# A change to a kernel

A Trainium2 kernel in raw Bass. Each change is traced through the code before it is run; then its result is given, and at the end why.

## The inputs

From the reference program:

~~~python
D_MODEL = 1024
BATCH = 1
SEQ = 256
DEPTH = 1
DEC_BATCH = 8
DEC_SEQ = 8
PAST_LEN = 2048
PAGE_SIZE = 128
D_CONF = D_MODEL
CONF_KERNEL = 31
D_SSM = D_MODEL
SSM_HEAD_DIM = 64
SSM_HEADS = D_SSM // SSM_HEAD_DIM
SSM_GROUPS = 2
SSM_HPG = SSM_HEADS // SSM_GROUPS
SSM_STATE = 128
SSM_CONV = 4
SSD_CHUNK = 128
XBC_DIM = D_SSM + 2 * SSM_GROUPS * SSM_STATE
D_MIX = D_CONF + D_SSM
IN_COLS = 2 * D_CONF + D_SSM + XBC_DIM + SSM_HEADS
MOE_GROUPS = 4
EXPERTS_PER_GROUP = 8
N_EXPERTS = MOE_GROUPS * EXPERTS_PER_GROUP
TOP_K_INNER = 2
D_EXPERT = D_MODEL // 2
EPS = 1e-6
kernel_name = 'hymba_conformer_ssd_hmoe_step'
~~~

The reference program's inputs, by name, type and shape:

~~~text
x_prompt: float32 [1, 256, 1024]
x_sample: float32 [8, 8, 1024]
state_conf_conv: float32 [1, 8, 30, 1024]
state_ssm_conv: float32 [1, 8, 3, 1536]
state_ssm: float32 [1, 8, 16, 64, 128]
ln_mix: float32 [1, 1024]
w_in: float32 [1, 1024, 4624]
conf_dw_w: float32 [1, 31, 1024]
conf_dw_b: float32 [1, 1024]
conf_ln_g: float32 [1, 1024]
conf_ln_b: float32 [1, 1024]
ssm_conv_w: float32 [1, 4, 1536]
ssm_conv_b: float32 [1, 1536]
ssm_dt_bias: float32 [1, 16]
ssm_a_log: float32 [1, 16]
ssm_d: float32 [1, 16]
ssm_norm_g: float32 [1, 1024]
w_out: float32 [1, 2048, 1024]
ln_ffn: float32 [1, 1024]
router_group_w: float32 [1, 1024, 4]
router_group_b: float32 [1, 4]
router_expert_w: float32 [1, 4, 1024, 8]
router_expert_b: float32 [1, 4, 8]
expert_w_gate: float32 [1, 32, 1024, 512]
expert_w_up: float32 [1, 32, 1024, 512]
expert_w_down: float32 [1, 32, 512, 1024]
ln_final: float32 [1024]
~~~

## The kernel

This version passes the check below. Parts that the changes do not touch are left out, as marked.

~~~python
from contextlib import ExitStack
import concourse.bass as bass
from concourse import mybir
ALU = mybir.AluOpType
ACT = mybir.ActivationFunctionType
AX = mybir.AxisListType
F32 = mybir.dt.float32
I32 = mybir.dt.int32
P = 128
D = 1024
KD = D // P
TP = 256
NB, TB = 8, 8
TS = NB * TB
T = TP + TS
TILES = [(0, 128), (128, 128), (256, 64)]
# ... lines 17 to 32 left out
CAP = 64
# ... lines 34 to 37 left out
UNIT = 4096
UNITS = ["ub0", "ua0", "ub1", "ua1", "x0", "x1", "x2", "z0", "z1", "o0", "o1", "o2", "o3"]
# ... lines 40 to 47 left out
EXPERT = expert_units()
E_AT = {unit: j for j, unit in enumerate(EXPERT)}
# ... lines 50 to 52 left out
def bank_jobs():
    jobs = [(("xt", r, q), "dve") for r in range(3) for q in range(2)]
    for half in range(2):
        for c0 in (4 * half, 4 * half + 2):
            jobs += [(("in", b, c), "act") for b in "ba" for c in (c0, c0 + 1)]
            if c0 == 0:
                jobs += [(("par",), "act"), (("spar",), "act")]
                jobs += [(("cst", h, q), "act") for h in range(2) for q in range(2)]
        if half == 0:
            jobs += [(("in", "dt", 0), "act")]
        else:
            jobs += [(("dtT",), "act")]
    for c in range(XC_N):
        jobs += [(("in", "x", c), "act")]
        if c == 1:
            jobs += [(("us", q), "act") for q in range(2)]
# ... lines 69 to 73 left out
    jobs += z(0) + z(1)
    jobs += [(("xs", q), "act") for q in range(3)]
    jobs += z(2) + [(("mean4",), "act")] + z(3) + [(("mean",), "dve")] + z(4)
    jobs += scan_a(0)[0:2] + z(5) + scan_a(0)[2:] + z(6) + [(("var4",), "act")] + scan_a(1) + [(("eb", q), "act") for q in range(2)]
    jobs += [(("var",), "act")] + z(7)
    jobs += [((kind, 0, q), "act") for kind in ("yd", "st") for q in range(2)]
    jobs += [(("xT2",), "dve"), (("bc2",), "dve"), (("ac2",), "act"), (("seg2",), "act")]
    jobs += [(("eb2", g), "act") for g in range(G)]
    jobs += [(("hpT", q), "act") for q in range(2)] + [(("st", 1, q), "dve") for q in range(2)]
    jobs += [(("yo", q), "dve") for q in range(2)] + [(("yd", 1, q), "dve") for q in range(2)]
    jobs += [(("yds", g), "dve") for g in range(G)]
    for b in STATE_ORDER:
        jobs += [(("h0T", b, 0), "act"), (("h0T", b, 1), "dve")]
    jobs += [(("yos",), "dve"), (("yoT",), "dve")]
    for c in range(2):
        jobs += [(("sts", c, q), "dve") for q in range(2)]
    jobs += [((name,), "act") for name in ("rms4", "rms14", "rms", "rms1")]
    for c in range(2, NC):
        jobs += [(("sts", c, q), "dve") for q in range(2)]
    jobs += [(("out", 0, q), "dve") for q in range(2)] + [(("out", 1, 0), "dve")]
# ... lines 94 to 100 stand in the diff
N_CONV = J[("ac", 0)]
# ... lines 102 to 110 stand in the diff
    until.update({name: len(JOBS) for name in OUT_JOBS})
    until[("mean",)] = J[("seg", 0, 2)]
    banks, prev, last, held, own = [], [], {}, {}, {}
    b = -1
    for n, (name, _) in enumerate(JOBS):
# ... lines 116 to 133 left out
def moe_jobs():
    tokens = lambda i: [("tokens", (i, h), "xgt", 2 * i + h + 1) for h in range(2)]
    down = lambda i: [("down", 2 * i + j, "yo", 2 * i + j + 1) for j in range(2)]
    jobs = tokens(0)
    for i in range(NE // 2):
        jobs += [("gate", 2 * i + j, "hid", 2 * i + j + 1) for j in range(2)]
        jobs += tokens(i + 1) if i + 1 < NE // 2 else []
        jobs += down(i - 1) if i else []
        jobs += [("hidden", i, "hidt", i + 1)]
    return jobs + down(NE // 2 - 1)
MOE_JOBS = moe_jobs()
M = {(kind, at): n for n, (kind, at, _, _) in enumerate(MOE_JOBS)}
RANK = {}
for _who in ("act", "dve"):
    for _i, _n in enumerate([n for n, (_, who) in enumerate(JOBS) if who == _who]):
        RANK[_n] = _i
def build(nc, A, O):
    hn_dram = nc.dram_tensor("hn_scratch", (T, D), F32).ap()
    with ExitStack() as ctx:
        def sb(name, shape, dt=F32):
            return ctx.enter_context(nc.sbuf_tensor(name, shape, dt))
        sems = {}
        def S(name):
            if name not in sems:
                sems[name] = ctx.enter_context(nc.semaphore("s_" + name))
            return sems[name]
        bank = [ctx.enter_context(nc.psum_tensor(f"bank{i}", [P, 512], F32)) for i in range(8)]
        ring = sb("ring", [P, R, UNIT])
        xv = sb("x_v_y", [P, 3 * D + 2 * NC * T])
        xtf, vy = xv[:, 0:3 * D], xv[:, 3 * D:]
        xt = xtf.rearrange("p (r d) -> p r d", r=3)
        ra = sb("region_a", [P, NC * U_W + KD * T])
# ... lines 166 to 176 left out
        tri, later, before, ones = (masks[:, P * i:P * i + P] for i in range(4))
# ... lines 178 to 182 left out
        lnmix = sb("lnmix", [P, KD])
        lnffn = sb("lnffn", [P, KD])
# ... lines 185 to 196 left out
        ht = ra[:, NC * U_W:].rearrange("p (k t) -> p k t", k=KD)
# ... lines 198 to 206 left out
        wdt = xtf[:, 2304:2304 + KD * H].rearrange("p (k h) -> p k h", k=KD)
# ... lines 208 to 237 left out
        h2t = ra[:, 0:KD * T].rearrange("p (k t) -> p k t", k=KD)
        hn = vy[:, 0:3 * D].rearrange("p (r d) -> p r d", r=3)
        xgt = zf[:, 0:D].rearrange("p (k s) -> p k s", k=KD)
        xgt_more = zf[:, 0:512].rearrange("p (k s) -> p k s", k=KD)
        hidt = xcx[:, 4096:4608].rearrange("p (k s) -> p k s", k=4)
        hidt_more = xcx[:, 4096:4352].rearrange("p (k s) -> p k s", k=4)
        own_half = [slice(CAP * b, CAP * b + CAP) for b in range(2)]
        sil = [ra[own_half[b], UNIT:UNIT + 512] for b in range(2)]
        hid = [ra[own_half[b], UNIT + 512:UNIT + 1024] for b in range(2)]
        yo = zf[:, D:2 * D]
        yo_more = [zf[0:CAP, 512:1024], zf[0:CAP, 2048:2560]]
        wr = zf[:, 2048:2048 + KD * 36].rearrange("p (k n) -> p k n", k=KD)
# ... lines 250 to 253 left out
        at = [UNIT]
        def moe(n):
            at[0] += n
            assert at[0] <= NC * U_W + KD * T
            return ra[:, at[0] - n:at[0]]
# ... lines 259 to 263 left out
        og, sg4, t4 = (r3(moe(3 * NG)) for _ in range(3))
        le, o1, o2, s8, t8 = (r3(moe(3 * EG)) for _ in range(5))
        t32 = r3(moe(3 * NE))
        at[0] = UNIT + 1024
        cols = moe(3 * 16).rearrange("p (n r) -> p n r", r=3)
        val = moe(2 * 3 * 2 * NE).rearrange("p (o u c e) -> p o u c e", o=2, u=3, c=2)
        osel, osel_more = (zf[:, c0:c0 + 2 * 3 * CAP].rearrange("p (o u s) -> p o u s", o=2, u=3)
                           for c0 in (D + 2 * 3 * NE, 0))
        first = zf[:, 2048:2048 + 3 * P].rearrange("p (u s) -> p u s", u=3)
# ... lines 273 to 281 left out
        gcur = [moe(1).bitcast(I32) for _ in range(2)]
        mcount = moe(1).bitcast(I32)
        wait_word = moe(6)
        tokno = moe(T)
        back = [masks[:, T * b:T * b + T] for b in range(2)]
        gat = moe(D)
# ... lines 288 to 299 stand in the diff
            return slice(TILES[r][0], TILES[r][0] + TILES[r][1])
        def bc(ap, shape):
            return ap.to_broadcast(shape)
        def wait(eng, sem, value):
            if isinstance(value, int) and value <= 0:
                return
            eng.wait_ge(sem, value)
        def wait_apart(eng, sem, value):
            eng.wait_ge(S("ident"), 1)
            eng.wait_ge(sem, value)
        filled = S("filled")
        free = {"act": S("act_read"), "dve": S("dve_read")}
        def take(pe, *name):
            n = J[name]
            if PREV[n] is not None:
                pe.wait_ge(free[JOBS[PREV[n]][1]], RANK[PREV[n]] + 1)
            return bank[BANK[n]]
        def got(eng, *name):
            eng.wait_ge(filled, J[name] + 1)
            return bank[BANK[J[name]]]
        def read_of(name):
            n = J[name]
            return free[JOBS[n][1]], RANK[n] + 1
        def after_read(eng, *name):
            eng.wait_ge(*read_of(name))
        ring_in = [S(f"ring_in{s}") for s in range(R)]
        def landed(eng, unit):
            n = UNITS.index(unit)
            eng.wait_ge(ring_in[n % R], 16 * (n // R + 1))
            return ring[:, n % R, :]
        mix_slot = [ring[:, (N_MIX + m) % R, :] for m in range(R)]
        e_slot = [xcx[:, 0:UNIT], mix_slot[2], mix_slot[0], mix_slot[3], rb[:, 0:UNIT], mix_slot[1], mix_slot[4],
                  mix_slot[5], ra[:, 0:UNIT], vy[:, D:D + UNIT], xv[:, 0:UNIT]]
        n_slot = len(e_slot)
        expert_in = [S(f"expert_in{s}") for s in range(n_slot)]
        def expert_landed(eng, m, e):
# ... lines 336 to 341 stand in the diff
            return e_slot[j % n_slot]
        ctx.enter_context(nc.allow_non_contiguous_dma(reason="small parameters and state rows"))
        block = ctx.enter_context(nc.Block())
        w_in = A["w_in"][0].rearrange("(p k) c -> p k c", k=KD)
        w_out = A["w_out"][0].rearrange("(c p) n -> p c n", p=P)
        def expert_src(m, e):
            w = [A["expert_w_gate"], A["expert_w_up"], A["expert_w_down"]][m % 3]
            v = w[0, e] if isinstance(e, int) else w[0, bass.ds(e, 1)].rearrange("e a b -> (e a) b")
            return v.rearrange("(p k) f -> p (k f)", p=P)
        @block.sync
        def _(sp_):
            def load_x(r, sem):
                t0, n = TILES[r]
                src = A["x_prompt"][0, t0:t0 + n, :] if r < 2 else A["x_sample"].rearrange("b t d -> (b t) d")
                sp_.dma_start(xt[0:n, r, :], src).then_inc(sem, 16)
# ... lines 357 to 362 left out
            def slot_free(n):
                if n >= R:
                    old = UNITS[n - R]
                    if old == "o3":
                        sp_.wait_ge(filled, J[("outs",)] + 1)
                    elif old[0] == "o":
                        sp_.wait_ge(S("wo_used"), int(old[1]) + 1)
                    else:
                        sp_.wait_ge(filled, J[last[old]] + 1)
            def load_unit(n):
                kind, i = UNITS[n][:-1], int(UNITS[n][-1])
                if kind == "o":
                    dst, src = ring[:, n % R, :].rearrange("p (c n) -> p c n", c=4), w_out[:, 4 * i:4 * i + 4, :]
                else:
                    c0 = col[kind] + 512 * i
                    dst, src = ring[:, n % R, :].rearrange("p (k c) -> p k c", k=KD), w_in[:, :, c0:c0 + 512]
# ... lines 379 to 394 left out
            def load_expert(j):
                sp_.dma_start(e_slot[j % n_slot], expert_src(*EXPERT[j])).then_inc(expert_in[j % n_slot], 16)
# ... lines 397 to 402 left out
            sp_.wait_ge(filled, J[("seg", 1, 3)] + 1)
# ... lines 404 to 411 left out
            sp_.wait_ge(filled, J[("yos",)] + 1)
# ... lines 413 to 417 left out
            load_expert(0)
            for c in range(NC):
                sp_.wait_ge(S("h0_new"), c + 1)
                sp_.dma_start(pair(O["new_ssm_sample"], c), h0[c]).then_inc(S(f"h0_out{c // 4}"), 16)
                if c == 1:
                    slot_free(N_MIX + 2)
                    load_expert(1)
                if c == 3:
                    sp_.wait_ge(S("h0_out0"), 64)
                    load_expert(2)
                if c == 4:
                    slot_free(N_MIX + 3)
                    load_expert(3)
            sp_.wait_ge(filled, J[("sts", NC - 1, 1)] + 1)
            load_x(2, S("x_again"))
            load_expert(4)
            sp_.wait_ge(S("h0_out1"), 64)
            load_expert(5)
# ... lines 436 to 452 stand in the diff
            sp_.wait_ge(S("gu_done"), 1)
            for j in (n_slot, n_slot + 1):
                load_half(j, 1, expert_in[j % n_slot])
            for j in range(n_slot + 2, len(EXPERT)):
                m, e = EXPERT[j - n_slot]
# ... lines 458 to 461 left out
                load_expert(j)
# ... lines 463 to 470 left out
            with sp_.If(over > CAP):
                sp_.wait_ge(S("dn_done"), NE)
                with sp_.Fori(0, MAXPASS - 1) as q:
                    with sp_.Fori(0, NE) as e:
                        sp_.wait_ge(S("sl_next"), q * NE + e + 1)
                        for m in range(3):
                            sp_.dma_start(ring[:, m, :], expert_src(m, e)).then_inc(S("sl_w"), 16)
            few = O["y_sample"].rearrange("b t d -> (b t) d")
            for r in range(2):
                for q in range(2):
                    sp_.wait_ge(S("y_final"), 1 + 2 * r + q)
                    sp_.dma_start(O["y_prompt"][0, TILES[r][0]:TILES[r][0] + P, 512 * q:512 * q + 512],
# ... lines 483 to 488 left out
        def _(pool):
            own = [0]
            def link(ins):
                own[0] += 1
                ins.then_inc(S("pool_own"), 1)
                pool.wait_ge(S("pool_own"), own[0])
# ... lines 495 to 503 left out
            sel = lambda o, pat, op, fill, base, cm: pool.affine_select(
                out=o, in_=o, compare_op=op, fill=fill, base=base, pattern=pat, channel_multiplier=cm)
            sel(ident[:, :], [[-1, P]], ALU.not_equal, 1.0, 0, 1).then_inc(S("ident"), 1)
            sel(tri[:, :], [[1, P]], ALU.is_ge, 0.0, 0, -1)
            sel(later[:, :], [[1, P]], ALU.is_ge, 1.0, 0, -1)
            sel(before[:, :], [[-1, P]], ALU.is_ge, 1.0, 0, 1)
            sel(trib[0:TS, :], [[1, TS]], ALU.is_ge, 0.0, 0, -1)
            link(sel(laterb[0:TS, :], [[-1, TS]], ALU.is_gt, 0.0, 0, 1))
            for m in (trib, laterb):
                v = m[0:TS, :].rearrange("p (b i) -> p b i", b=NB)
                link(sel(v, [[-TB, NB], [0, TB]], ALU.is_ge, 0.0, 0, 1))
                link(sel(v, [[TB, NB], [0, TB]], ALU.is_ge, 0.0, TB - 1, -1))
            link(sel(bmask[0:TS, :], [[-TB, NB]], ALU.is_ge, 0.0, 0, 1))
            link(sel(bmask[0:TS, :], [[TB, NB]], ALU.is_ge, 0.0, TB - 1, -1))
# ... lines 518 to 524 left out
            def gate(c):
                a_, s_ = uac[c % 2], sig[c % 4]
                after_read(pool, "in", "a", c)
# ... lines 528 to 531 left out
            def tap(k):
# ... lines 533 to 539 left out
                pool.wait_ge(filled, J[("us", 1)] + 1)
# ... lines 541 to 543 left out
            for c in range(NC):
                gate(c)
                for _ in range({1: 4, 3: 8, 5: 6}.get(c, 0)):
# ... lines 547 to 552 left out
            pool.wait_ge(filled, J[("in", "x", 3)] + 1)
# ... lines 554 to 557 left out
            pool.wait_ge(filled, J[("in", "x", 7)] + 1)
# ... lines 559 to 561 left out
            after_read(pool, "in", "x", XC_N - 1)
# ... lines 563 to 577 left out
            for r in range(2):
                pool.wait_ge(S("dte"), r + 1)
                after_read(pool, "xT", r, 1)
# ... lines 581 to 589 left out
            pool.dma_start(wr[:, :, 0:NG], A["router_group_w"][0].rearrange("(p k) n -> p k n", k=KD))\
                .then_inc(S("wr_in"), 16)
            for g in range(NG):
                pool.dma_start(wr[:, :, NG + EG * g:NG + EG * g + EG],
                               A["router_expert_w"][0, g].rearrange("(p k) n -> p k n", k=KD))\
# ... lines 595 to 601 left out
                      channel_multiplier=0, allow_small_or_imprecise_dtypes=True)
            pool.iota(desc4, [[-1, NG]], base=NG, channel_multiplier=0, allow_small_or_imprecise_dtypes=True)
            pool.iota(desc8, [[-1, EG]], base=EG, channel_multiplier=0, allow_small_or_imprecise_dtypes=True)
            pool.iota(tokid, [[P, 3]], base=-int(BIG), channel_multiplier=1, allow_small_or_imprecise_dtypes=True)
            pool.iota(tokno, [[1, T]], base=0, channel_multiplier=0, allow_small_or_imprecise_dtypes=True)
# ... lines 607 to 620 stand in the diff
            pool.wait_ge(S("gath"), 16 * (NE // 2 - 1))
            over = pool.value_load(mcount[0:1, 0:1], min_val=0, max_val=T)
            with pool.If(over > CAP):
                pool.wait_ge(S("xg_T"), NE)
                pool.memset(gat[0:CAP, :], 0.0).then_inc(S("sl_next"), 1)
                with pool.Fori(0, MAXPASS - 1) as q:
                    pool.wait_ge(S("sl_idx"), q + 1)
                    carry_wait(2)
                    with pool.Fori(0, NE) as e:
# ... lines 630 to 633 left out
                        pool.indirect_dma_start(gat[0:CAP, :], None, hn_dram[:, :],
# ... lines 635 to 640 left out
        def _(pe):
            pe.wait_ge(S("ident"), 1)
            for r, (t0, n) in enumerate(TILES):
                pe.wait_ge(S("xn"), r + 1)
                for q in range(2):
                    pt = take(pe, "xt", r, q)
                    for k in range(4):
                        ins = pe.transpose(pt[:, P * k:P * k + n], xt[0:n, r, 4 * q + k:D:KD], ident[0:n, 0:n])
                    ins.then_inc(filled, 1)
            pe.wait_ge(*read_of(("xt", 2, 1)))
            def project(name, unit, c):
                pt = take(pe, *name)
                if unit is None:
                    w, m = wdt, H
                else:
                    w, m = landed(pe, unit).rearrange("p (k c) -> p k c", k=KD)[:, :, P * c:P * c + P], P
                for k in range(KD):
                    ins = pe.matmul(pt[0:m, 0:T], w[:, k, :], ht[:, k, :], start=k == 0, stop=k == KD - 1)
                ins.then_inc(filled, 1)
            def parameters_T():
                pe.wait_ge(S("par_in"), 16 * 10)
                pt = take(pe, "par")
# ... lines 663 to 666 left out
                pt = take(pe, "spar")
# ... lines 668 to 671 left out
                for h in range(2):
                    for q in range(2):
                        pt = take(pe, "cst", h, q)
# ... lines 675 to 679 left out
            for half in range(2):
                for c0 in (4 * half, 4 * half + 2):
                    for b in "ba":
                        for c in (c0, c0 + 1):
                            project(("in", b, c), f"u{b}{half}", c % 4)
                    if c0 == 0:
# ... lines 686 to 689 left out
            after_read(pe, "in", "dt", 0)
            pt = take(pe, "dtT")
# ... lines 692 to 695 left out
            for c in range(XC_N):
                project(("in", "x", c), f"x{c // 4}", c % 4)
                if c == 1:
                    pe.wait_ge(S("glu"), NC)
                    for q in range(2):
                        pt = take(pe, "us", q)
# ... lines 702 to 704 left out
            def chunk_sums(name, chunks):
                pt = take(pe, name)
# ... lines 707 to 710 left out
            def total(name, quarters):
                after_read(pe, name + "4")
                pe.matmul(take(pe, name)[:, 0:T], ones[:, :], quarters, start=True, stop=True).then_inc(filled, 1)
            def z_tile(c):
                project(("in", "z", c), f"z{c // 4}", c % 4)
            def scan_x(r):
                tt = toks(r)
                for q in range(2):
                    pe.wait_ge(S("xact"), q + 1)
                    pt = take(pe, "xT", r, q)
# ... lines 721 to 866 left out
            for i in range(NB // 2):
                for b in STATE_ORDER[2 * i + 2:2 * i + 4]:
                    states_T(b)
                for g in range(G):
                    for j in range(2):
                        b = STATE_ORDER[2 * i + j]
                        after_read(pe, "h0T", b, g)
                        rows, c0 = TS * g + 32 * j, TS * b + 32 * j
                        ins = pe.matmul(yos[rows:rows + 32, :], cm[:, g, c0:c0 + 32],
# ... lines 876 to 878 left out
            def sample_rows_T():
                after_read(pe, "yos")
                pt = take(pe, "yoT")
# ... lines 882 to 884 left out
            def state_update(c):
# ... lines 886 to 888 left out
                for q in range(2):
                    rows = slice(TS * g + 32 * q, TS * g + 32 * q + 32)
                    pt = take(pe, "sts", c, q)
                    pe.matmul(pt[:, :].rearrange("p (b n) -> p b n", b=4), xw2[rows, P * (c % 4):P * (c % 4) + P],
                              bm[rows, :, :], start=True, stop=True).then_inc(filled, 1)
            ob = [take(pe, "out", r, q) for r in range(2) for q in range(2)] + [take(pe, "outs")]
# ... lines 895 to 927 left out
            def h2_T(r):
                n = TILES[r][1]
                pe.wait_ge(S("x2"), r + 1)
                for q in range(2):
                    pt = take(pe, "h2", r, q)
                    for k in range(4):
                        ins = pe.transpose(pt[:, P * k:P * k + n], xt[0:n, r, 4 * q + k:D:KD], ident[0:n, 0:n])
                    ins.then_inc(filled, 1)
            def logits(pt, r):
                t0, n = TILES[r]
                for k in range(KD):
                    if k % 4 == 0:
                        after_read(pe, "h2", r, k // 4)
                    ins = pe.matmul(pt[0:n, 36 * r:36 * r + 36], h2t[:, k, t0:t0 + n], wr[:, k, :],
                                    start=k == 0, stop=k == KD - 1)
# ... lines 943 to 949 left out
            pt = take(pe, "lg")
# ... lines 951 to 955 left out
            logits(take(pe, "lg2"), 2).then_inc(filled, 1)
            def residual(r, halves=range(2)):
                n = TILES[r][1]
                pe.wait_ge(S("x2"), r + 1)
                for q in halves:
                    dst = acc[2 * r + q][:, :] if r < 2 else acc[4][TS * q:TS * q + TS, :]
# ... lines 962 to 968 stand in the diff
                k = TILES[r][1]
                return pe.matmul(pt[:, NE * to:NE * (to + n)].rearrange("p (a e) -> p a e", e=NE), m[0:k, :],
                                 bc(aa[0:k, r:r + 1, :], [k, n, NE]), **st)
            counts(ones, 0, 1, 3, start=True, stop=False)
            counts(before, 0, 0, start=False, stop=False)
            counts(before, 1, 1, start=False, stop=False)
# ... lines 975 to 994 stand in the diff
                    for h in range(2):
                        ins = pe.matmul(pt[CAP * h:CAP * h + CAP, 0:2 * NE], osel[0:n, w, r, :],
# ... lines 997 to 1005 stand in the diff
                    ins = pe.transpose(to[:, P * k:P * k + P], gat[:, 4 * h + k:D:KD], ident[:, :])
                ins.then_inc(S("xg_T"), 1)
            def tokens_T_more():
                for k in range(KD):
                    ins = pe.transpose(b_t[:, CAP * k:CAP * k + CAP], gat[0:CAP, k:D:KD], ident[0:CAP, 0:CAP])
                return ins
            def carry_wait():
                pe.transpose(b_t[:, 0:P], ident[:, :], ident[:, :])
            def gate_up(to, x, wg, wu, first=False):
                for k in range(KD):
# ... lines 1016 to 1021 stand in the diff
                        ins.then_inc(S("gu_half"), 1)
                return ins
            def hidden_T(i):
                to = job_free(pe, "hidden", i)
                pe.wait_ge(S("hid"), 2 * i + 2)
                for k in range(4):
                    ins = pe.transpose(to[:, P * k:P * k + P], hid_pair[:, k:FE:4], ident[:, :])
# ... lines 1029 to 1033 left out
            def down(to, x, wd):
                for k in range(4):
                    for q in range(2):
                        ins = pe.matmul(to[CAP * q:CAP * q + CAP, :], x[:, k, :],
                                        wd[:, D * k + 512 * q:D * k + 512 * q + 512], start=k == 0, stop=k == 3)
                return ins
            def down_half(to, x, wd, q):
                for k in range(4):
                    for h in range(2):
                        c0 = D * k + 512 * q + 256 * h
                        ins = pe.matmul(to[CAP * h:CAP * h + CAP, 0:256], x[:, k, :], wd[:, c0:c0 + 256],
# ... lines 1045 to 1050 left out
            def to_tile(rows, of, r, q, end=False):
                t0, n = TILES[r]
# ... lines 1053 to 1057 left out
                    ins = to_tile(rows, of, r, q)
                return ins
            yo_of = [yo[:, 512 * q:512 * q + 512] for q in range(2)]
            def combine_most(i):
                pe.wait_ge(S("places"), i + 1)
                pe.wait_ge(S("yo"), 2 * i + 2)
# ... lines 1064 to 1070 stand in the diff
                        combine_most(i - 2)
                    gate, up = expert_landed(pe, 0, e), expert_landed(pe, 1, e)
                    to = job_free(pe, "gate", e)
                    pe.wait_ge(S("xgt"), 2 * i + 2 if e else 1)
# ... lines 1075 to 1080 stand in the diff
                if i >= 2:
                    combine_rest(i - 2)
                if i:
                    expert_down(2 * i - 2)
                    expert_down(2 * i - 1)
                hidden_T(i)
# ... lines 1087 to 1093 left out
            down_half(job_bank("hidden", NE // 2 - 1), hidt[:, :, own_half[1]], w_down, 1).then_inc(S("dn_done"), 1)
            with pe.If(over > CAP):
                pe.wait_ge(S("yo"), NE)
                with pe.Fori(0, MAXPASS - 1) as q:
                    pe.wait_ge(S("sl_osel"), q + 1)
                    slot_values(b_gu, osel_more).then_inc(S("sl_slots"), 1)
# ... lines 1100 to 1125 left out
        def _(act):
            act.dma_start(lnmix[:, :], A["ln_mix"].rearrange("a (p k) -> (a p) k", k=KD)).then_inc(S("mix_in"), 16)
            act.wait_ge(S("eps"), 1)
            act.activation(rst[:, 7:8], ssq[:, 7:8], ACT.Sqrt)
            for r, (t0, n) in enumerate(TILES):
# ... lines 1131 to 1143 left out
            ld(lnffn[:, :], A["ln_ffn"].rearrange("a (p k) -> (a p) k", k=KD))
            def glu_parts(c0):
                for c in (c0, c0 + 1):
# ... lines 1147 to 1149 left out
                for c in (c0, c0 + 1):
                    pt = got(act, "in", "a", c)
                    wait(act, S("glu"), c - 1)
                    act.activation(uac[c % 2], pt[:, 0:T], ACT.Copy).then_inc(free["act"], 1)
            act.wait_ge(filled, J[("xt", 2, 1)] + 1)
# ... lines 1155 to 1158 left out
            act.activation(par[:, :, :], v[:, :, N_SPAR:], ACT.Copy).then_inc(S("par"), 1)
            act.wait_ge(S("consts"), 1)
            def state_cols(v, c0, n):
                act.activation(spar[:, c0:c0 + n, :], v[:, :, 0:SW + 1], ACT.Copy)
                for c in range(n):
                    ins = act.activation(xb_seq[:, c0 + c, :, 0:SH],
                                         v[:, c, SW + 1:N_SPAR].rearrange("p (b t) -> p b t", b=NB), ACT.Copy)
# ... lines 1166 to 1170 left out
            for h in range(2):
                for q in range(2):
                    pt = got(act, "cst", h, q)
                    for c in range(4):
                        ins = act.activation(u_seq[:, 4 * q + c, 4 * h:4 * h + 4, 0:HIST],
                                             pt[:, 120 * c:120 * c + 120].rearrange("p (b t) -> p b t", b=4), ACT.Copy)
# ... lines 1177 to 1180 left out
            act.activation(dtr[:, T:T + TS], pt[0:H, TP:T], ACT.Copy).then_inc(free["act"], 1)
# ... lines 1182 to 1192 left out
            for c in range(XC_N):
                pt = got(act, "in", "x", c)
                act.activation(xb[:, c, SH:SH + TP], pt[:, 0:TP], ACT.Copy)
                act.activation(xs[:, c, :], pt[:, TP - SH:T], ACT.Copy).then_inc(free["act"], 1)
# ... lines 1197 to 1219 left out
            def quarters(name, dst):
                act.activation(dst, got(act, name)[:, 0:T], ACT.Copy, scale=1.0 / 32).then_inc(free["act"], 1)
# ... lines 1222 to 1226 left out
            after_read(act, "xs", 2)
# ... lines 1228 to 1254 left out
            z_tile(6, ACT.Copy)
# ... lines 1256 to 1261 left out
            z_tile(7, ACT.Copy)
            for q in range(2):
                act.activation(yt[:, 4 * q:4 * q + 4, toks(0)], c4(got(act, "yd", 0, q)), ACT.Copy)\
                    .then_inc(free["act"], 1)
            for q in range(2):
                act.activation(hp[:, 4 * q:4 * q + 4, :], c4(got(act, "st", 0, q)), ACT.Copy).then_inc(free["act"], 1)
# ... lines 1268 to 1276 left out
            for q in range(2):
                act.activation(hpt[:, 4 * q:4 * q + 4, :], c4(got(act, "hpT", q)), ACT.Copy).then_inc(free["act"], 1)
            after_read(act, "in", "z", 7)
# ... lines 1280 to 1286 left out
            for c, b in enumerate(STATE_ORDER):
# ... lines 1288 to 1290 left out
                act.activation(h0t[c % 4][:, 0:512], pt[:, :], ACT.Copy).then_inc(free["act"], 1)
# ... lines 1292 to 1301 left out
            def square2(r):
                n = TILES[r][1]
# ... lines 1304 to 1309 left out
            def normed(r):
                n = TILES[r][1]
                act.wait_ge(S("rinv"), r + 1)
                act.activation(hn[0:n, r, :], xt[0:n, r, :], ACT.Copy, scale=rst[0:n, 3 + r:4 + r])\
                    .then_inc(S("hn"), 1)
            for r, (t0, n) in enumerate(TILES):
                square2(r)
                normed(r)
                act.wait_ge(S("hn"), r + 1)
                act.dma_start(hn_dram[t0:t0 + n, :], hn[0:n, r, :]).then_inc(S("hn_out"), 16)
            act.wait_ge(S("g_in"), 1)
# ... lines 1321 to 1326 stand in the diff
                wait(act, S("hid"), e - 1)
                act.activation(sil[b], job_bank("gate", e)[0:CAP, :], ACT.Silu).then_inc(S("sil"), 1)
            def rows_back(e):
                act.wait_ge(S("dn_done"), e + 1)
                pt = job_bank("down", e)
                for q in range(2):
                    ins = act.activation(yo[own_half[e % 2], 512 * q:512 * q + 512],
                                         pt[CAP * q:CAP * q + CAP, :], ACT.Copy)
                ins.then_inc(S("yo"), 1)
            for i in range(NE // 2):
# ... lines 1337 to 1343 left out
                act.activation(hidt, job_bank("hidden", i)[:, :].rearrange("p (k s) -> p k s", k=4), ACT.Copy)\
                    .then_inc(S("hidt"), 1)
            over = act.value_load(mcount[0:1, 0:1], min_val=0, max_val=T)
            with act.If(over > CAP):
                with act.Fori(0, MAXPASS - 1) as q:
                    with act.Fori(0, NE) as e:
# ... lines 1350 to 1353 left out
                        act.activation(hidt_more, b_t[:, 0:4 * CAP].rearrange("p (k s) -> p k s", k=4), ACT.Copy)\
                            .then_inc(S("sl_hidt"), 1)
            act.activation(ssq[:, 6:7], ssq[:, 7:8], ACT.Sqrt)
            def square3(m, i, to):
                act.wait_ge(S("summed"), i + 1)
                act.activation(junk, acc[m][:, :], ACT.Square, accum_out=to).then_inc(S("sq3"), 1)
                act.wait_ge(S("sq3"), i + 1)
            def part(to, of, rows):
                act.activation(to, of, ACT.Identity, scale=1.0 / D, bias=ssq[rows, 7:8]).then_inc(S("part3"), 1)
            def root(to, of, rest, n):
                act.wait_ge(S("part3"), n)
                act.activation(to, of, ACT.Sqrt, scale=1.0 / D, bias=rest).then_inc(S("rt3"), 1)
            square3(0, 0, ssq[:, 0:1])
            part(rst[:, 7:8], ssq[:, 0:1], slice(0, P))
            square3(2, 1, ssq[:, 1:2])
            part(ssq[:, 5:6], ssq[:, 1:2], slice(0, P))
# ... lines 1370 to 1374 left out
            part(rst[0:TS, 6:7], ssq[TS:P, 2:3], slice(TS, P))
            part(rst[TS:P, 6:7], ssq[0:TS, 2:3], slice(0, TS))
# ... lines 1377 to 1383 left out
        def _(dve):
            own = [0]
            def link(ins):
                own[0] += 1
                ins.then_inc(S("dve_own"), 1)
                dve.wait_ge(S("dve_own"), own[0])
# ... lines 1390 to 1392 left out
            def x_scaled(r):
                n = TILES[r][1]
# ... lines 1395 to 1398 left out
            def x_gain(r):
                n = TILES[r][1]
# ... lines 1401 to 1412 left out
            def conv(src, dst, w, bias_row, taps, chunks, ready, sem, step, between=None):
                n = 0
                for c0 in range(0, chunks, 2):
                    if between is not None:
                        between(c0)
                    ready(c0 + 1)
                    for k in range(taps):
                        for c in (c0, c0 + 1):
                            v, acc = src[:, c, k:k + TP], bank[6 + c % 2][:, 0:TP]
                            o = acc if k < taps - 1 else dst[:, c, 0:TP]
                            if k == 0:
                                wait(dve, sem, c - 1)
                                ins = dve.tensor_scalar(o, v, w[:, c, 0:1], w[:, c, bias_row:bias_row + 1],
                                                        ALU.mult, ALU.add)
                            else:
                                dve.wait_ge(step, n if k == taps - 1 and c > c0 else n - 1)
# ... lines 1429 to 1432 left out
                            else:
                                ins.then_inc(sem, 1)
# ... lines 1435 to 1655 left out
            tt_(first.rearrange("p u (j s) -> p u j s", j=2), bc(slotno.unsqueeze(1).unsqueeze(1), [P, 3, 2, CAP]),
                bc(first_at.unsqueeze(3), [P, 3, 2, CAP]), ALU.is_equal).then_inc(S("first"), 1)
# ... lines 1658 to 1674 left out
            tt_(val[:, :, :, 1, :], ee, bc(cols[:, M_W1:M_W2 + 1, :].unsqueeze(3), [P, 2, 3, NE]), ALU.mult)\
                .then_inc(S("osel"), 1)
            def tokens(i, h):
                dve.wait_ge(S("xg_T"), 2 * i + h + 1)
# ... lines 1679 to 1700 left out
            pair_indices(got(dve, "slots")).then_inc(S("idx"), 1)
            slot_indices(got(dve, "slots"))
            pair_values(got(dve, "slots")).then_inc(free["dve"], 1)
# ... lines 1704 to 1708 left out
            for i in range(NE // 2):
                wait(dve, S("hid_T"), i)
                for e in (2 * i, 2 * i + 1):
                    dve.wait_ge(S("sil"), e + 1)
                    tt_(hid[e % 2], sil[e % 2], job_bank("gate", e)[CAP:P, :], ALU.mult).then_inc(S("hid"), 1)
# ... lines 1714 to 1731 left out
            half_back(job_bank("down", NE - 1), 0).then_inc(S("yo_half"), 1)
            dve.wait_ge(S("dn_done"), NE)
            half_back(job_bank("hidden", NE // 2 - 1), 1).then_inc(S("yo"), 1)
# ... lines 1735 to 1782 left out
    arrays, ins, outs = {}, {}, {}
# ... lines 1784 to 1786 left out
        ins[name] = nc.dram_tensor(f"in_{name}", a.shape, mybir.dt.from_np(a.dtype), kind="ExternalInput").ap()
# ... lines 1788 to 1792 left out
~~~

## The check

Each version is built for the chip and then run in the instruction-level simulator with its race detector on. The run must end, and the outputs must be finite and agree with the reference within bounds. A version can fail by a data race, a semaphore race, a deadlock, NaN or inf, wrong values, a read of memory that it has not written, or a refusal by the build. The simulator fills memory that was never written with NaN and refuses most reads of bytes that still belong to an earlier tile.

## Change 1, to the kernel above

~~~diff
--- before.py
+++ after.py
@@ -94,7 +94,7 @@
     jobs += [(("h2", 0, q), "dve") for q in range(2)] + [(("out", 1, 1), "dve")]
     jobs += [(("h2", 1, q), "dve") for q in range(2)] + [(("outs",), "dve")]
     jobs += [(("lg",), "dve")] + [(("h2", 2, q), "dve") for q in range(2)]
-    jobs += [(("lg2",), "dve"), (("rank",), "dve"), (("slots",), "dve")]
+    jobs += [(("lg2",), "dve"), (("rank",), "dve"), (("sel", 0), "act"), (("sel", 1), "act"), (("slots",), "dve")]
     return jobs
 JOBS = bank_jobs()
 J = {name: n for n, (name, _) in enumerate(JOBS)}
@@ -102,9 +102,9 @@
 OUT_JOBS = [("out", r, q) for r in range(2) for q in range(2)] + [("outs",)]
 def bank_table():
     fixed = {("yos",): 2, ("mean",): 3, ("h2", 2, 0): 1, ("h2", 2, 1): 2, ("lg2",): 0, ("rank",): 1,
-             ("slots",): 1}
+             ("sel", 0): 0, ("sel", 1): 2, ("slots",): 2}
     aside = {J[("mean",)]: [("mean",)], J[("h0T", 0, 0)]: [("yos",)], J[("yoT",)]: OUT_JOBS, J[("h2", 0, 0)]: [("lg",)]}
-    for name in (("h2", 2, 0), ("h2", 2, 1), ("lg2",), ("rank",), ("slots",)):
+    for name in (("h2", 2, 0), ("h2", 2, 1), ("lg2",), ("rank",), ("sel", 0), ("sel", 1), ("slots",)):
         aside[J[name]] = [name]
     until = {name: J[name] + 1 for name in fixed}
     until[("lg",)] = J[("lg",)] + 1
@@ -288,12 +288,12 @@
         hid_pair = ra[:, UNIT + 512:UNIT + 1024]
         b_gu, b_t, b_dn = bank[0], bank[1], bank[2]
         def job_bank(kind, at):
-            return bank[(M[kind, at] + 2) % 3]
+            return bank[(M[kind, at] + 1) % 3]
         def job_free(pe, kind, at):
             n = M[kind, at]
             if n >= 3:
                 pe.wait_ge(S(MOE_JOBS[n - 3][2]), MOE_JOBS[n - 3][3])
-            return bank[(n + 2) % 3]
+            return bank[(n + 1) % 3]
         acc = bank[3:8]
         M_SSUM, M_G1, M_M1, M_M2, M_E, M_R, M_W1, M_W2, M_S1, M_S2, M_T, M_D = range(12)
         def toks(r):
@@ -336,6 +336,8 @@
             j = E_AT[m, e]
             if j == n_slot - 2:
                 eng.wait_ge(S("tenth_half"), 16)
+            if j == n_slot - 1:
+                eng.wait_ge(S("last_part"), 16)
             if j in (n_slot, n_slot + 1):
                 eng.wait_ge(S("first_halves"), 32)
             eng.wait_ge(expert_in[j % n_slot], 16 * (j // n_slot + 1))
@@ -436,17 +438,20 @@
             for m in range(4, R):
                 slot_free(N_MIX + m)
                 load_expert(m + 2)
+            def load_part(j, c0, c1, sem):
+                sp_.dma_start(e_slot[j % n_slot][:, c0:c1], expert_src(*EXPERT[j])[:, c0:c1]).then_inc(sem, 16)
             def load_half(j, h, sem):
-                part = slice(UNIT // 2 * h, UNIT // 2 * h + UNIT // 2)
-                sp_.dma_start(e_slot[j % n_slot][:, part], expert_src(*EXPERT[j])[:, part]).then_inc(sem, 16)
+                load_part(j, UNIT // 2 * h, UNIT // 2 * h + UNIT // 2, sem)
             load_half(n_slot - 2, 1, S("tenth_half"))
             sp_.wait_ge(filled, J[("lg2",)] + 1)
             load_expert(n_slot - 3)
+            sp_.wait_ge(S("kept"), 1)
+            sp_.wait_ge(S("hn"), 3)
+            load_part(n_slot - 1, 0, 3 * D, S("last_part"))
             sp_.wait_ge(S("hn_out"), 48)
-            sp_.wait_ge(S("xg_T"), 2)
+            sp_.wait_ge(filled, J[("sel", 1)] + 1)
             load_half(n_slot - 2, 0, expert_in[n_slot - 2])
-            sp_.wait_ge(S("kept"), 1)
-            load_expert(n_slot - 1)
+            load_part(n_slot - 1, 3 * D, UNIT, expert_in[n_slot - 1])
             sp_.wait_ge(S("gu_half"), 1)
             for j in (n_slot, n_slot + 1):
                 load_half(j, 0, S("first_halves"))
@@ -607,14 +612,12 @@
             pool.memset(halfrow, 0.0)
             pool.memset(gidx, int(BIG)).then_inc(S("rconst"), 1)
             pool.wait_ge(filled, J[("outs",)] + 1)
-            link(pool.memset(gat, 0.0))
             pool.wait_ge(S("hn_out"), 48)
             pool.wait_ge(S("idx"), 1)
             def carry_wait(w):
                 pool.tensor_tensor(wait_word[:, w:w + 1], halfrow, halfrow, ALU.add)
             for i in range(1, NE // 2):
-                if i > 1:
-                    pool.wait_ge(S("xg_T"), 2 * i)
+                pool.wait_ge(S("xg_T"), 2 * i)
                 pool.indirect_dma_start(gat, None, hn_dram[:, :],
                                         bass.IndirectOffsetOnAxis(ap=gpair[:, i:i + 1], axis=0),
                                         bounds_check=T - 1, oob_is_err=False).then_inc(S("gath"), 16)
@@ -962,7 +965,8 @@
                     ins = pe.matmul(dst, ident[0:n, 0:n], xt[0:n, r, 512 * q:512 * q + 512], start=True, stop=False)
                 return ins
             residual(0)
-            residual(1, [0])
+            residual(1)
+            residual(2).then_inc(S("kept"), 1)
             pe.wait_ge(S("chosen"), 1)
             pt = take(pe, "rank")
             def counts(m, r, to, n=1, **st):
@@ -975,20 +979,15 @@
             counts(ones, 1, 2, 2, start=False, stop=False)
             counts(before, 2, 2, start=False, stop=False)
             counts(ones, 2, 3, start=False, stop=True).then_inc(filled, 1)
-            residual(2)
-            residual(1, [1]).then_inc(S("kept"), 1)
             pe.wait_ge(S("hn"), 3)
             pe.wait_ge(S("first"), 1)
-            after_read(pe, "h2", 2, 1)
-            after_read(pe, "lg2")
             for h in range(2):
-                to = job_bank("tokens", (0, h))
-                for k in range(4):
-                    for r in range(3):
-                        n = TILES[r][1]
-                        ins = pe.matmul(to[:, P * k:P * k + P], hn[0:n, r, 4 * h + k:D:KD], first[0:n, r, :],
-                                        start=r == 0, stop=r == 2)
-                ins.then_inc(S("xg_T"), 1)
+                pt = take(pe, "sel", h)
+                for r in range(3):
+                    n = TILES[r][1]
+                    ins = pe.matmul(pt[:, :], first[0:n, r, :], hn[0:n, r, 512 * h:512 * h + 512],
+                                    start=r == 0, stop=r == 2)
+                ins.then_inc(filled, 1)
             def slot_values(pt, osel):
                 for n_, (r, w) in enumerate([(r, w) for r in range(3) for w in range(2)]):
                     n = TILES[r][1]
@@ -997,9 +996,6 @@
                                         val[0:n, w, r, :, :].rearrange("p c e -> p (c e)"),
                                         start=n_ == 0, stop=n_ == 5)
                 return ins
-            pe.wait_ge(S("osel"), 1)
-            slot_values(take(pe, "slots"), osel).then_inc(filled, 1)
-            pe.wait_ge(free["act"], len([1 for _, who in JOBS if who == "act"]))
             def tokens_T(i, h):
                 to = job_free(pe, "tokens", (i, h))
                 for k in range(4):
@@ -1016,6 +1012,8 @@
                     st = dict(start=k == 0, stop=k == KD - 1)
                     if first and k == 4:
                         pe.wait_ge(S("xgt"), 2)
+                        pe.wait_ge(S("osel"), 1)
+                        slot_values(take(pe, "slots"), osel).then_inc(filled, 1)
                     pe.matmul(to[0:CAP, :], x[:, k, :], wg[:, FE * k:FE * k + FE], **st)
                     ins = pe.matmul(to[CAP:P, :], x[:, k, :], wu[:, FE * k:FE * k + FE], **st)
                     if first and k == 3:
@@ -1064,7 +1062,10 @@
                 to_tokens(back[i % 2], yo_of, PARTS[:-1])
             def combine_rest(i):
                 to_tokens(back[i % 2], yo_of, PARTS[-1:]).then_inc(S("added"), 1)
-            after_read(pe, "slots")
+            after_read(pe, "rank")
+            after_read(pe, "sel", 1)
+            for h in range(2):
+                tokens_T(0, h)
             for i in range(NE // 2):
                 for e in (2 * i, 2 * i + 1):
                     if i >= 2 and e % 2:
@@ -1075,6 +1076,8 @@
                     gate_up(to, xgt[:, :, own_half[e % 2]], gate, up, first=e == 0).then_inc(S("gu_done"), 1)
                 more = i + 1 < NE // 2
                 if more:
+                    if i == 0:
+                        after_read(pe, "slots")
                     pe.wait_ge(S("gath"), 16 * (i + 1))
                     for h in range(2):
                         tokens_T(i + 1, h)
@@ -1321,6 +1324,8 @@
             act.activation(sg4[:, :, :], sg4[:, :, :], ACT.Exp).then_inc(S("g_exp"), 1)
             act.wait_ge(S("e_in"), 1)
             act.activation(cols[:, M_E, :], cols[:, M_D, :], ACT.Exp).then_inc(S("e_exp"), 1)
+            for h in range(2):
+                act.activation(gat[:, 512 * h:512 * h + 512], got(act, "sel", h)[:, :], ACT.Copy).then_inc(free["act"], 1)
             def silu(e):
                 b = e % 2
                 act.wait_ge(S("gu_done"), e + 1)
~~~

### Trace

1. The diff, hunk by hunk.
- `bank_jobs`: two jobs `("sel", 0)`, `("sel", 1)` read by "act", between `("rank",)` and `("slots",)`; `J`, `RANK` and `filled` counts shift.
- `bank_table`: sel 0 on bank 0, sel 1 on bank 2, slots moves from bank 1 to bank 2.
- `job_bank`/`job_free`: rotation `(n + 2) % 3` becomes `(n + 1) % 3`.
- `expert_landed`: slot 10 also waits `last_part` 16.
- SP: `load_part`; slot 10 (`xv[:, 0:4096]`) loads as 0:3072 (after `kept` 1, `hn` 3) and 3072:4096; the `xg_T` 2 wait becomes `filled` at sel 1.
- Pool: `memset(gat, 0.0)` removed; the `xg_T` wait now also at i = 1.
- PE: all residuals move before `rank`; selection matmuls write sel banks; `slot_values` moves into `gate_up` at k = 4; the `free["act"]` total wait goes; `tokens_T(0, h)` added; `after_read(pe, "slots")` moves.
- ACT: copies sel banks into `gat`.

2. Bank numbers. `MOE_JOBS`: n0 tokens(0,0), n1 tokens(0,1), n2 gate 0, n3 gate 1, n4 tokens(1,0), n5 tokens(1,1), n6 hidden 0, n7 gate 2. New banks: 1, 2, 0, 1, 2, 0, 1, 2. From n = 3 on, `job_free` waits for job n − 3, the same bank under any offset. For n < 3 it waits for nothing, so explicit waits must cover banks 1, 2, 0.

3. Sel jobs. Bank 0 last held lg2, bank 2 held h2(2,1); `take` waits on the reader of `PREV`, whose computation (lines 116 to 133) is left out. Shapes: `first[0:n, r, :]` is [n, 128], the moving operand [n, 512], the output one full bank, `start=r == 0`. Old layout: column s of chunk k held `hn[token s, 4h+k::8]`; `tokens_T` transposes `gat[:, 4 * h + k:D:KD]` with `gat[s] = hn[token s]`, the same values. The `filled` order on PE is rank, sel 0, sel 1, slots, as in `JOBS`.

4. `tokens_T(0, 0)` writes bank 1 after `after_read(pe, "rank")`; both h run after `after_read(pe, "sel", 1)`, which covers the reads of `gat` and frees bank 2. ACT's two sel copies are last in its rank order, so this wait reaches the full ACT count and replaces the removed total wait. Gate 0 on bank 0 follows the read of sel 0 by the same count.

5. Slots on bank 2. The previous content is tokens(0,1), not a bank job. `pe.wait_ge(S("xgt"), 2)` stands directly before `slot_values`, and 2 is the count for DVE's read of tokens(0,1), so bank 2 is free. Gate 0's open accumulation sits in bank 0. The Trainium skill, "PSUM — Partial Sum Buffer", states that a first matmul clears written-bits only in the bank of its output, so the group in bank 0 is untouched. Next writer of bank 2 is n4, tokens(1,0), guarded by the moved `after_read(pe, "slots")` at i = 0.

6. Can the later slots job close a cycle? DVE order: `osel` increment, `tokens` defined at 1677, lines 1679 to 1700 left out, then `pair_indices(got(dve, "slots"))` at 1701. PE now fills slots only after `xgt` 2. If DVE issues `tokens(0, h)` before line 1701, nothing cycles; if after it, PE and DVE block each other. The call site is left out. In the old order PE produced `xg_T` 2 before slots, and `pe.wait_ge(S("xgt"), 2 * i + 2 if e else 1)` fits early copies, but the printed lines do not decide it. PE's gate 0 also needs experts in slots 0 and 1, loaded long before. SP: `kept` 1 comes before `rank`, sel 1 needs `hn` 3 and `first` 1; no wait there points back at SP.

7. SP writes. Slot 10 part 0:3072 overwrites `xt`: PE's reads end at `kept`, now on `residual(2)`, the last of them; ACT's `normed` reads end at `hn` 3. Part 3072:4096 is `vy[:, 0:1024]`, which is `hn[:, 0, :]`; slot 9 half 0 is `vy[:, 1024:3072]`, `hn` tiles 1 and 2. Readers are the `hn_dram` stores (`hn_out` 48) and the sel matmuls (`filled` at sel 1); both waits precede. Each part has its own semaphore, one increment of 16, and `expert_in[10]` keeps one 16 per round.

8. `gat` without the memset. Who writes it before the first read? ACT writes all 128 partitions × 1024 columns from the sel banks; empty slots get zeros from zero columns of `first`. Rows the gather skips then keep finite data. The gather for i = 1 waits `xg_T` 2, after `tokens_T(0, 1)` read `gat`, which itself followed ACT's write. Trip 2 waits 4, trip 15 waits 30.

9. Where does `gat` lie, and who used those bytes earlier? `at[0] = UNIT + 1024` = 5120; cols 48, val 384 give 5552; allocations at 273 to 281 are left out; then 2 + 1 + 6 + 320 give at least 5881, so `gat` starts at 5881 or later in `ra`. `h2t` (0:2560) does not reach it. The mixer regions of `ra` were released to Pool's memset by `filled` at outs; ACT's copy follows `filled` at sel 0, later on PE. The first `moe` allocations from 4096 (`og` to `t32`, about 264 plus left-out lines 259 to 263) would have to exceed 1785 floats to overlap; ACT also follows `first`, after the routing.

10. Removed waits. `link` took only its own `pool_own` pair. The memset formerly stood between `memset(gidx)` and the gathers; the `idx` wait orders those. In PE, the old `after_read(pe, "slots")` before the loop also ordered DVE's index reads before the whole loop. DVE reads `val` no further in printed lines; `val` (from 5168) lies above `hid` (4608:5120). `osel` lies at `zf[:, 1216:1600]`, inside `yo`, which ACT writes only after `dn_done`, later than slots on PE. `xgt` (`zf[:, 0:1024]`) does not overlap it.

11. Earlier residuals. `residual(1)` half 1 and `residual(2)` write `acc[3]` (bank 6) and `acc[4]` (bank 7) without `take`, now before `chosen` 1. Which job last held banks 6 and 7 is computed in left-out lines. The out banks are read before `x2` r + 1, which `residual` waits. `("lg",)` is set aside on some bank not printed; `logits(take(pe, "lg2"), 2)` precedes the residuals. If lg sat on bank 6, DVE's read of lg could collide with half 1, which the old order placed after `chosen`. Against that, DVE reads lg before h2(2, q), and `logits` for r = 2 waits `after_read(pe, "h2", 2, k // 4)`, a higher `dve_read` count than lg. So lg is read before any residual runs; h2(2, q), lg2 and rank sit on banks 1, 2, 0, 1, outside `acc`.

12. Weighing. No printed line yields a fault. The open points are DVE's call site for `tokens(0, h)` (deadlock if late) and `PREV`. The riskiest new access is `slot_values` into bank 2 in the middle of gate 0, closed by `pe.wait_ge(S("xgt"), 2)` before it and `after_read(pe, "slots")` before tokens(1,0). The forecast is a pass.

Verdict before the run: it passes the check (chance of passing: 74 in 100).

### Result

The version passed the check. It also gave the right result on a Trainium2 chip.

## Why change 1 passed

A near version failed with a data race:

~~~text
RaceCondition: Single-core race (core 0)
WRITE(x_v_y) without proper synchronization with prior op READ(x_v_y) that updates s_hn_out to 16, but this WRITE only waited on s_hn_out >= 0. Both are SDMA packets (numbered per (queue, engine) ring, over the whole run, in the order their producers registered them): prior is packets on HWDGE queue of Activation (qActDynamicHW) engines 0,1,2,3,4,5,6,7,8,9,10,11,12,13,14,15 (#21 on engine 0); current is packets on HWDGE queue of SP (qSPDynamicHW) engines 0,1,2,3,4,5,6,7,8,9,10,11,12,13,14,15 (#56 on engine 0): different DMA queues, and nothing but a waited semaphore orders packets across queue [cut]
[cut]
~~~

From that version to this one:

~~~diff
--- before.py
+++ after.py
@@ -337,4 +337,6 @@
             if j == n_slot - 2:
                 eng.wait_ge(S("tenth_half"), 16)
+            if j == n_slot - 1:
+                eng.wait_ge(S("last_part"), 16)
             if j in (n_slot, n_slot + 1):
                 eng.wait_ge(S("first_halves"), 32)
@@ -437,7 +439,8 @@
                 slot_free(N_MIX + m)
                 load_expert(m + 2)
+            def load_part(j, c0, c1, sem):
+                sp_.dma_start(e_slot[j % n_slot][:, c0:c1], expert_src(*EXPERT[j])[:, c0:c1]).then_inc(sem, 16)
             def load_half(j, h, sem):
-                part = slice(UNIT // 2 * h, UNIT // 2 * h + UNIT // 2)
-                sp_.dma_start(e_slot[j % n_slot][:, part], expert_src(*EXPERT[j])[:, part]).then_inc(sem, 16)
+                load_part(j, UNIT // 2 * h, UNIT // 2 * h + UNIT // 2, sem)
             load_half(n_slot - 2, 1, S("tenth_half"))
             sp_.wait_ge(filled, J[("lg2",)] + 1)
@@ -445,8 +448,9 @@
             sp_.wait_ge(S("kept"), 1)
             sp_.wait_ge(S("hn"), 3)
-            load_expert(n_slot - 1)
+            load_part(n_slot - 1, 0, 3 * D, S("last_part"))
             sp_.wait_ge(S("hn_out"), 48)
             sp_.wait_ge(filled, J[("sel", 1)] + 1)
             load_half(n_slot - 2, 0, expert_in[n_slot - 2])
+            load_part(n_slot - 1, 3 * D, UNIT, expert_in[n_slot - 1])
             sp_.wait_ge(S("gu_half"), 1)
             for j in (n_slot, n_slot + 1):
~~~

The tightest place is the SP load into the last expert slot, `xv[:, 0:UNIT]`. `xtf` is `xv[:, 0:3 * D]` (0:3072) and `vy` starts at 3072, so columns 3072:4096 are `vy[:, 0:1024]`, which is `hn[:, 0, :]`. ACT stores that tile with `act.dma_start(hn_dram[t0:t0 + n, :], hn[0:n, r, :]).then_inc(S("hn_out"), 16)`.

The near version ran `load_expert(n_slot - 1)` whole, directly after the waits for `kept` 1 and `hn` 3 and ahead of the wait for `hn_out` 48. Those counts say that `xt` has been read and `hn` written, not that the stores have finished. The message names this pair: a read of `x_v_y` on the Activation queue "that updates s_hn_out to 16", the first tile's store, against a write on the SP queue that "only waited on s_hn_out >= 0".

The passing version splits the load. `load_part(n_slot - 1, 0, 3 * D, S("last_part"))` touches only `xt`. The part `3 * D` to `UNIT` is issued after `sp_.wait_ge(S("hn_out"), 48)`, three stores of 16, and after `filled` at `("sel", 1)`, which covers the selection matmuls that read `hn`. `expert_landed` waits on both semaphores.

The rule comes from the message: only a waited semaphore orders packets across queues. The Trainium skill, "DMA: Bandwidth & Descriptors", agrees: the ordering a kernel author has between DMAs on different queues is the completion semaphore. The near version on a chip: not run.

The trace in hindsight. Step 7 decided it: it placed columns 3072:4096 of slot 10 on `hn[:, 0, :]` and found the `hn_out` 48 and sel 1 waits ahead of that part. One count in step 9 is false: with 4 groups of 8 experts, `og` to `t32` take 3 × 12 + 5 × 24 + 96 = 252 floats, not about 264, which leaves its conclusion unchanged. Step 12 ranked the `slot_values` write into bank 2 as riskiest, while the near version broke at step 7's load.

Steps 3, 6, 9 and 11 rested on left-out lines: `PREV`, the DVE call site of `tokens(0, h)`, the `moe` allocations, and the bank of `("lg",)`. The run ended with no race reported, which settles these for the check: no cycle between `xgt` 2 and the slots job, and no unordered overlap at `gat` or on banks 6 and 7.

To carry over. When a DMA into a reused SBUF range is moved earlier, map its columns onto every alias of that range and check that each outgoing DMA on another queue that reads them is waited on by its completion semaphore; a count that only says the data was produced does not cover the store.
